# Two-layer transformer trunk with mixed attention heads, gated unit and FFN

A Trainium2 kernel in Tile, and a series of changes to it. Each change is traced through the code, then its result is given.

The kernel keeps the activations `xT` in SBUF and streams weight blocks of 128 rows through `raw` tiles; `split` turns each block into a high part `wH` and a low part `wL`, and `three` multiplies them with `hH`/`hL` or `gH`/`gL` on TensorE. After each block `boundary()` runs the functions queued for that block number in `pe_q`, `ev_q` and `lo_q`, then splits block b + 3, then runs `post_q`. Each layer has 44 blocks of input projections (attention heads, `v` and `U` units), 16 blocks of `w_out`, and three groups of FFN blocks. PSUM tiles come from `pp`, `sp` and `tp` with two slots per tag; `tp` serves the norms, transposes, attention outputs and `rs_ps` under tag `t`. The code is traced inside `tc.manual_schedule()`, so block numbers fix the order in which each engine meets its work, and tile accesses give the waits between engines.

## The inputs

The reference program's inputs, by name, type and shape:

~~~text
x: float32 [1, 256, 2048]
norm_mix: float32 [2, 2048]
w_in: float32 [2, 2048, 5632]
lambda_q1: float32 [2, 64]
lambda_k1: float32 [2, 64]
lambda_q2: float32 [2, 64]
lambda_k2: float32 [2, 64]
diff_subln: float32 [2, 128]
sgu_ln_g: float32 [2, 512]
sgu_ln_b: float32 [2, 512]
sgu_w: float32 [2, 4, 128, 128]
sgu_b: float32 [2, 4, 128]
w_out: float32 [2, 2048, 2048]
norm_ffn: float32 [2, 2048]
w_up: float32 [2, 2048, 11264]
conv_w: float32 [2, 3, 11264]
conv_b: float32 [2, 11264]
w_down: float32 [2, 5632, 2048]
norm_final: float32 [2048]
~~~

## The kernel

This version passes the check below.

~~~python
import math
from collections import defaultdict
from contextlib import ExitStack
import numpy as np
import concourse.bass as bass
import concourse.tile as tile
from concourse import mybir
from concourse._compat import with_exitstack
F32 = mybir.dt.float32
F32R = mybir.dt.float32r
AF = mybir.ActivationFunctionType
ALU = mybir.AluOpType
D = 2048
S = 256
L = 2
NA, NB, NC_ = 6, 6, 4
FFN = 5632
EPS = 1e-6
KT = D // 128
FT = FFN // 128
GROUPS = (16, 16, 12)
NEG = -1.0e30
COL = {"qa": 0, "ka": 768, "va": 1536, "qb": 2304, "kb": 3072, "vb": 3840, "u": 4608, "v": 5120}
UNITS = [
    ("V", "vb", 0, 512), ("V", "vb", 512, 256),
    ("H", "b", 0), ("V", "va", 0, 512),
    ("H", "b", 1), ("V", "va", 512, 256),
    ("H", "b", 2), ("H", "a", 0), ("H", "b", 3), ("H", "a", 1), ("H", "b", 4), ("H", "a", 2), ("H", "b", 5),
    ("H", "a", 3), ("H", "a", 4), ("H", "a", 5),
    ("V", "v", 0, 512), ("U", 0), ("U", 1),
]
MIX = [("b", h) for h in range(NB)] + [("a", h) for h in range(NA)] + [("c", h) for h in range(NC_)]
MIX_ROW = {"a": 0, "b": NA * 128, "c": (NA + NB) * 128}
def in_blocks():
    out = []
    for u in UNITS:
        if u[0] == "V":
            c0, n = COL[u[1]] + u[2], u[3]
            kk = 2048 // n
            out += [("V", c0, n, k, kk) for k in range(0, KT, kk)]
        elif u[0] == "H":
            out += [("T", COL["q" + u[1]] + 128 * u[2]), ("T", COL["k" + u[1]] + 128 * u[2])]
        else:
            out += [("T", COL["u"] + 256 * u[1]), ("T", COL["u"] + 256 * u[1] + 128)]
    return out
@with_exitstack
def trunk(ctx, tc, x, w_in, w_out, w_up, w_dn, w_dn3, gains, subln, lam_v, ln, sgu_w, sgu_b, conv, rope, amask, bmask,
          ident_d, out):
    nc = tc.nc
    MM = nc.tensor.matmul
    ACT = nc.scalar.activation
    TT = nc.vector.tensor_tensor
    STT = nc.vector.scalar_tensor_tensor
    PTT = nc.gpsimd.tensor_tensor
    const = ctx.enter_context(tc.tile_pool(name="const", bufs=1))
    lay = ctx.enter_context(tc.tile_pool(name="lay", bufs=1))
    big = ctx.enter_context(tc.tile_pool(name="big", bufs=1))
    wr_p = ctx.enter_context(tc.tile_pool(name="wr", bufs=3))
    wh_p = ctx.enter_context(tc.tile_pool(name="wh", bufs=3))
    wl_p = ctx.enter_context(tc.tile_pool(name="wl", bufs=3))
    tmp = ctx.enter_context(tc.tile_pool(name="tmp", bufs=2))
    vp = ctx.enter_context(tc.tile_pool(name="vp", bufs=1))
    pp = ctx.enter_context(tc.tile_pool(name="pp", bufs=2, space=bass.MemoryType.PSUM))
    sp = ctx.enter_context(tc.tile_pool(name="sp", bufs=2, space=bass.MemoryType.PSUM))
    tp = ctx.enter_context(tc.tile_pool(name="tp", bufs=2, space=bass.MemoryType.PSUM))
    xT = big.tile([128, KT, S], F32, name="xT")
    hH = big.tile([128, KT, S], F32R, name="hH")
    hL = big.tile([128, KT, S], F32R, name="hL")
    gH = big.tile([128, KT, S], F32R, name="gH")
    gL = big.tile([128, KT, S], F32R, name="gL")
    gain_t = const.tile([128, 2 * L + 1, KT], F32, name="gain_t")
    subln_t = const.tile([128, L], F32, name="subln_t")
    nlam = const.tile([128, L], F32, name="nlam")
    am = const.tile([128, 384], F32, name="am")
    bm = const.tile([128, 256], F32, name="bm")
    ident = const.tile([128, 128], F32, name="ident")
    ones = const.tile([128, 128], F32, name="ones")
    eps_t = const.tile([128, 1], F32, name="eps_t")
    kz = [[const.tile([128, S], F32, name=f"kz{i}{j}") for j in range(2)] for i in range(2)]
    accs = {}
    rstd_b = const.tile([128, S], F32, name="rstd_b")
    rstd_t = const.tile([128, 2], F32, name="rstd_t")
    blocks = []
    for l in range(L):
        for i in range(len(in_blocks())):
            blocks.append(w_in[l, i])
        for i in range(16):
            blocks.append(w_out[l, i])
        f0 = 0
        for g, n in enumerate(GROUPS):
            for i in range(2 * f0, 2 * (f0 + n)):
                blocks.append(w_up[l, i])
            for i in range(16):
                blocks.append(w_dn[l, g, i] if n == 16 else w_dn3[l, i])
            f0 += n
    NBLK = len(blocks)
    raw, wH, wL = {}, {}, {}
    def load(i, part=None):
        if i >= NBLK:
            return
        n = blocks[i].shape[-1]
        if i not in raw:
            raw[i] = wr_p.tile([128, 2048], F32, tag="raw", name="raw")
        c = slice(0, n) if part is None else part
        nc.sync.dma_start(out=raw[i][:, c], in_=blocks[i][:, c])
    def split(i, part=None):
        if i >= NBLK:
            return
        n = blocks[i].shape[-1]
        r = raw[i]
        if i not in wH:
            wH[i] = wh_p.tile([128, 2048], F32R, tag="wh", name="wh")
            wL[i] = wl_p.tile([128, 2048], F32R, tag="wl", name="wl")
        c = slice(0, n) if part is None else part
        nc.scalar.copy(wH[i][:, c], r[:, c])
        TT(wL[i][:, c], r[:, c], wH[i].bitcast(F32)[:, c], op=ALU.subtract)
        if c.stop == n:
            raw.pop(i)
            load(i + 3)
    pe_q, ev_q, lo_q, post_q = (defaultdict(list) for _ in range(4))
    cur = [0]
    def boundary():
        b = cur[0]
        for q in (pe_q, ev_q, lo_q):
            for f in q.pop(b, []):
                f()
        split(b + 3)
        for f in post_q.pop(b, []):
            f()
        cur[0] = b + 1
    def three(ps, wh, wl, ah, al, start, stop, flip=False):
        trip = ((wh, ah), (wh, al), (wl, ah))
        for j, (a, b) in enumerate(trip):
            if flip:
                a, b = b, a
            MM(ps, lhsT=a, rhs=b, start=start and j == 0, stop=stop and j == 2)
    def prep1(l_idx, e):
        g = gain_t[:, l_idx, e:e + 1]
        ACT(hH[:, e, :], xT[:, e, :], AF.Copy, scale=g)
        STT(hL[:, e, :], in0=xT[:, e, :], scalar=g, in1=hH.bitcast(F32)[:, e, :], op0=ALU.mult, op1=ALU.subtract)
    def prep(l_idx, d, first, sq=True):
        xs = xT[:, d:d + 2, :]
        for e in (d, d + 1):
            prep1(l_idx, e)
        if sq:
            squares(xs, first)
    def squares(xs, first):
        if first:
            accs[0] = tmp.tile([128, 2, S], F32, tag="e", name="acc")
            ACT(accs[0], xs, AF.Square)
        else:
            sq = tmp.tile([128, 2, S], F32, tag="sh", name="sq")
            ACT(sq, xs, AF.Square)
            PTT(accs[0], accs[0], sq, op=ALU.add)
    def norm_pe(tok):
        ps = tp.tile([128, 512], F32, tag="t", name="nps")
        for j in range(2):
            MM(ps[:, :S], lhsT=ones, rhs=accs[0][:, j, :], start=j == 0, stop=j == 1)
        if tok:
            for t in range(2):
                for j in range(2):
                    MM(ps[:, S + 2 * t:S + 2 * t + 1], lhsT=accs[0][:, j, 128 * t:128 * t + 128], rhs=ones[:, :1],
                       start=j == 0, stop=j == 1)
        return ps
    def norm_post(ps, tok):
        sd = tmp.tile([128, S], F32, tag="qk", name="sd")
        if tok:
            sdt = tmp.tile([128, 2], F32, tag="tiny", bufs=6, name="sdt")
            ACT(sdt, ps[:, S:S + 4:2], AF.Sqrt, scale=1.0 / D, bias=eps_t[:, :1])
            nc.vector.reciprocal(rstd_t, sdt)
        ACT(sd, ps[:, :S], AF.Sqrt, scale=1.0 / D, bias=eps_t[:, :1])
        nc.vector.reciprocal(rstd_b, sd)
    def sched_norm(b, tok, extra=None):
        box = {}
        pe_q[b].append(lambda: box.update(ps=norm_pe(tok)))
        def ev():
            norm_post(box["ps"], tok)
            if extra:
                extra()
        ev_q[b].append(ev)
    P = {}
    def layer_params(l):
        P["ln"] = lay.tile([128, 2, NC_], F32, tag="ln", name="ln_t")
        nc.sync.dma_start(out=P["ln"], in_=ln[l])
        P["wm"] = lay.tile([128, NC_, 128], F32, tag="wm", name="wm")
        nc.sync.dma_start(out=P["wm"], in_=sgu_w[l])
        P["bs"] = lay.tile([128, NC_, 128], F32, tag="bs", name="bs")
        nc.sync.dma_start(out=P["bs"], in_=sgu_b[l].partition_broadcast(128))
        P["conv"] = lay.tile([128, 2 * FT, 4], F32, tag="conv", name="conv_t")
        nc.sync.dma_start(out=P["conv"], in_=conv[l])
        for h in range(NC_):
            nc.gpsimd.affine_select(out=P["wm"][:, h, :], in_=P["wm"][:, h, :], pattern=[[1, 128]],
                                    compare_op=ALU.is_ge, fill=0.0, base=0, channel_multiplier=-1)
    def load_rope():
        P["rope"] = lay.tile([128, 4, S], F32, tag="rope", name="rope_t")
        nc.sync.dma_start(out=P["rope"], in_=rope)
    def scale_rope():
        for j in (2, 3, 0, 1):
            PTT(P["rope"][:, j, :], P["rope"][:, j, :], rstd_b, op=ALU.mult)
    def setup():
        nc.sync.dma_start(out=ident, in_=ident_d)
        nc.sync.dma_start(out=subln_t, in_=subln)
        lv = tmp.tile([128, L, 2, 2, 64], F32, tag="qk", name="lv")
        nc.sync.dma_start(out=lv, in_=lam_v.partition_broadcast(128))
        nc.sync.dma_start(out=am, in_=amask)
        nc.sync.dma_start(out=bm, in_=bmask)
        nc.gpsimd.memset(ones, 1.0)
        nc.gpsimd.memset(eps_t, EPS)
        for i in range(2):
            nc.gpsimd.memset(kz[i][0][64:, :], 0.0)
            nc.gpsimd.memset(kz[i][1][:64, :], 0.0)
        return lv
    def setup_lam(lv):
        pr = tmp.tile([128, L, 2, 64], F32, tag="sh", name="pr")
        TT(pr, lv[:, :, :, 0, :], lv[:, :, :, 1, :], op=ALU.mult)
        dots = tmp.tile([128, L, 2], F32, tag="tiny", bufs=6, name="dots")
        nc.vector.reduce_sum(dots, pr, axis=mybir.AxisListType.X)
        ex = tmp.tile([128, L, 2], F32, tag="tiny", bufs=6, name="ex")
        ACT(ex, dots, AF.Exp)
        for l in range(L):
            li = 0.8 - 0.6 * math.exp(-0.3 * l)
            STT(nlam[:, l:l + 1], in0=ex[:, l, 1:2], scalar=-li, in1=ex[:, l, 0:1], op0=ALU.add, op1=ALU.subtract)
            nc.vector.tensor_scalar(subln_t[:, l:l + 1], subln_t[:, l:l + 1], 1.0 - li, None, op0=ALU.mult)
    vt = {}
    SWAP_A = [(i + 16) % 32 for i in range(32)]
    SWAP_B = [(i + 8) % 16 if i < 16 else i for i in range(32)]
    BATCH = 3
    ob = {}
    ss = {}
    def rope_ev(ps, kind, swap):
        r = P["rope"]
        o = 0 if kind == "a" else 2
        C = r[:, o, :].unsqueeze(1).to_broadcast([128, 2, S])
        Sg = r[:, o + 1, :].unsqueeze(1).to_broadcast([128, 2, S])
        qk = tmp.tile([128, 2, S], F32, tag="qk", name="qk")
        sh = tmp.tile([128, 2, S], F32, tag="sh", name="sh")
        nc.vector.stream_shuffle(sh, ps[:, 0, :], mask=swap)
        PTT(sh, sh, Sg, op=ALU.mult)
        TT(qk, ps[:, 0, :].rearrange("p (a b) -> p a b", a=2), C, op=ALU.mult)
        return qk, sh
    def scores(q, k):
        s = sp.tile([128, 512], F32, tag="s", name="s")
        MM(s[:, 0:128], lhsT=q[:, 0:128], rhs=k[:, 0:128], start=True, stop=True)
        MM(s[:, 128:384], lhsT=q[:, 128:256], rhs=k, start=True, stop=True)
        return s
    SEG = ((0, 128), (128, 384))
    def softmax(ss_, mask, scale, l):
        n = len(ss_)
        e = tmp.tile([128, 2, 384], F32, tag="e", name="e")
        m = tmp.tile([128, 2, 2], F32, tag="tiny", bufs=6, name="m")
        for i, s in enumerate(ss_):
            for t, (a, b) in enumerate(SEG):
                nc.vector.tensor_tensor_reduce(e[:, i, a:b], s[:, a:b], mask[t], scale=1.0, scalar=-3.0e38,
                                               op0=ALU.add, op1=ALU.max, accum_out=m[:, i, t:t + 1])
        nc.vector.tensor_scalar(m[:, :n, :], m[:, :n, :], -scale, None, op0=ALU.mult)
        for i in range(n):
            for t, (a, b) in enumerate(SEG):
                ACT(e[:, i, a:b], e[:, i, a:b], AF.Exp, scale=scale, bias=m[:, i, t:t + 1], accum_out=l[:, i, t:t + 1])
        return e
    def transposes(e):
        ps = tp.tile([128, 512], F32, tag="t", name="pt_ps")
        for j in range(3):
            nc.tensor.transpose(ps[:, 128 * j:128 * j + 128], e[:, 128 * j:128 * j + 128], ident)
        return ps
    def pt_ev(ps):
        pt = tmp.tile([128, 384], F32, tag="pt", name="pt")
        nc.scalar.copy(pt, ps[:, :384])
        return pt
    def put_hi(pos, src):
        nc.scalar.copy(gH[:, pos, :], src)
    def put_lo(pos, src):
        TT(gL[:, pos, :], src, gH.bitcast(F32)[:, pos, :], op=ALU.subtract)
    def head_a(h, b, ps):
        st = {}
        pos = MIX.index(("a", h))
        sc = 128.0 ** -0.5
        def ev():
            qk, sh = rope_ev(ps, "a", SWAP_A)
            st["qk"], st["sh"] = qk, sh
        ev_q[b].append(ev)
        post_q[b].append(lambda: TT(st["qk"], st["qk"], st["sh"], op=ALU.add))
        b += 1
        pe_q[b + 1].append(lambda: st.update(s=scores(st["qk"][:, 0, :], st["qk"][:, 1, :])))
        def soft():
            r = tmp.tile([128, 2, 2], F32, tag="tiny", bufs=6, name="r")
            e = softmax([st["s"]], (am[:, 0:128], am[:, 128:384]), sc, r)
            nc.vector.reciprocal(r[:, 0, :], r[:, 0, :])
            for t, (a, c) in enumerate(SEG):
                ACT(e[:, 0, a:c], e[:, 0, a:c], AF.Copy, scale=r[:, 0, t:t + 1])
            st["e"] = e[:, 0, :]
        post_q[b + 1].append(soft)
        pe_q[b + 3].append(lambda: st.update(t=transposes(st["e"])))
        ev_q[b + 3].append(lambda: st.update(pt=pt_ev(st["t"])))
        def pv():
            o = tp.tile([128, 512], F32, tag="t", name="o_ps")
            v = vt["va"]
            MM(o[:, :256], lhsT=v[:, 0, 128 * h:128 * h + 128], rhs=st["pt"][:, 0:256], start=True, stop=False)
            MM(o[:, 128:256], lhsT=v[:, 1, 128 * h:128 * h + 128], rhs=st["pt"][:, 256:384], start=False, stop=True)
            st["o"] = o
        pe_q[b + 4].append(pv)
        ev_q[b + 4].append(lambda: put_hi(pos, st["o"][:, :S]))
        lo_q[b + 4].append(lambda: put_lo(pos, st["o"][:, :S]))
    def head_b(l, h, b, ps):
        st = {}
        pos = MIX.index(("b", h))
        sc = 64.0 ** -0.5
        def ev():
            st["qk"], st["sh"] = rope_ev(ps, "b", SWAP_B)
        ev_q[b].append(ev)
        def add():
            qk, sh = st["qk"], st["sh"]
            k1, k2 = kz[h % 2]
            TT(qk[:, 0, :], qk[:, 0, :], sh[:, 0, :], op=ALU.add)
            TT(k1[:64, :], qk[:64, 1, :], sh[:64, 1, :], op=ALU.add)
            TT(k2[64:, :], qk[64:, 1, :], sh[64:, 1, :], op=ALU.add)
            st["q"] = qk[:, 0, :]
        post_q[b].append(add)
        b += 1
        pe_q[b + 1].append(lambda: st.update(s=[scores(st["q"], k) for k in kz[h % 2]]))
        def soft():
            j = h % BATCH
            if j == 0:
                ss["t"] = tmp.tile([128, 2 * BATCH], F32, tag="ss", bufs=2, name="ss")
                ss["r"] = tmp.tile([128, 2 * BATCH], F32, tag="ssr", bufs=2, name="ssr")
            st["ss"], st["r"] = ss["t"], ss["r"]
            r = tmp.tile([128, 2, 2], F32, tag="tiny", bufs=6, name="lb")
            e = softmax(st["s"], (bm[:, 128:256], bm), sc, r)
            nc.vector.reciprocal(st["r"][:, 2 * j:2 * j + 2], r[:, 0, :])
            nc.vector.reciprocal(r[:, 1, :], r[:, 1, :])
            STT(r[:, 0, :], in0=r[:, 0, :], scalar=nlam[:, l:l + 1], in1=r[:, 1, :], op0=ALU.mult, op1=ALU.mult)
            for t, (a, c) in enumerate(SEG):
                STT(e[:, 0, a:c], in0=e[:, 1, a:c], scalar=r[:, 0, t:t + 1], in1=e[:, 0, a:c], op0=ALU.mult, op1=ALU.add)
            st["e"] = e[:, 0, :]
        post_q[b + 1].append(soft)
        pe_q[b + 3].append(lambda: st.update(t=transposes(st["e"])))
        ev_q[b + 3].append(lambda: st.update(pt=pt_ev(st["t"])))
        def pv():
            o = tp.tile([128, 512], F32, tag="t", name="ob_ps")
            v, pt = vt["vb"], st["pt"]
            cs = slice(128 * h, 128 * h + 128)
            MM(o[:, 0:128], lhsT=pt[:, 0:128], rhs=v[:, 0, cs], start=True, stop=True)
            MM(o[:, 128:256], lhsT=pt[:, 128:256], rhs=v[:, 0, cs], start=True, stop=False)
            MM(o[:, 128:256], lhsT=pt[:, 256:384], rhs=v[:, 1, cs], start=False, stop=True)
            st["o"] = o
        pe_q[b + 4].append(pv)
        def oev():
            o = tmp.tile([128, 2, 128], F32, tag="ob", bufs=BATCH + 1, name="ob")
            sq = tmp.tile([128, 2, 128], F32, tag="sh", name="sqo")
            for t in range(2):
                i = 2 * (h % BATCH) + t
                ACT(sq[:, t, :], st["o"][:, 128 * t:128 * t + 128], AF.Square, scale=st["r"][:, i:i + 1],
                    accum_out=st["ss"][:, i:i + 1])
            nc.scalar.copy(o, st["o"][:, :256].rearrange("p (a b) -> p a b", a=2))
            ob[h] = o
        ev_q[b + 4].append(oev)
        if h % BATCH == BATCH - 1:
            hs = list(range(h - BATCH + 1, h + 1))
            def rs():
                r = st["ss"]
                ACT(r, r, AF.Sqrt, scale=1.0 / 128, bias=eps_t[:, :1])
                nc.vector.reciprocal(r, r)
                TT(r, r, st["r"], op=ALU.mult)
                for j, g in enumerate(hs):
                    for t in range(2):
                        ACT(ob[g][:, t, :], ob[g][:, t, :], AF.Copy, scale=r[:, 2 * j + t:2 * j + t + 1])
            post_q[b + 4].append(rs)
            for j, g in enumerate(hs):
                def tr(g=g):
                    z = tp.tile([128, 512], F32, tag="t", name="z_ps")
                    for t in range(2):
                        nc.tensor.transpose(z[:, 128 * t:128 * t + 128], ob[g][:, t, :], ident)
                    ob[g] = z
                def zev(g=g):
                    z = ob[g]
                    p = MIX.index(("b", g))
                    ACT(gH[:, p, :], z[:, :S], AF.Copy, scale=subln_t[:, l:l + 1])
                def zpost(g=g):
                    z = ob.pop(g)
                    p = MIX.index(("b", g))
                    STT(gL[:, p, :], in0=z[:, :S], scalar=subln_t[:, l:l + 1], in1=gH.bitcast(F32)[:, p, :], op0=ALU.mult,
                        op1=ALU.subtract)
                pe_q[b + 6 + j].append(tr)
                ev_q[b + 6 + j].append(zev)
                lo_q[b + 6 + j].append(zpost)
    def sgu_bias(b):
        st = {}
        def rows():
            rs = tp.tile([128, 512], F32, tag="t", name="rs_ps")
            MM(rs, lhsT=ones, rhs=P["wm"].rearrange("p a b -> p (a b)"), start=True, stop=True)
            st["rs"] = rs
        pe_q[b].append(rows)
        def bias():
            for g in range(NC_):
                STT(P["bs"][:, g, :], in0=st["rs"][:, 128 * g:128 * g + 128], scalar=P["ln"][:, 1, g:g + 1],
                    in1=P["bs"][:, g, :], op0=ALU.mult, op1=ALU.add)
        ev_q[b].append(bias)
    def sgu(b, ps):
        st = {}
        def gel():
            vn = vp.tile([128, 2, 512], F32, tag="vn", name="vn")
            vt["vn"] = vn
            mv = tmp.tile([128, 2, 2], F32, tag="tiny", bufs=6, name="mv")
            for t in range(2):
                ACT(vn[:, t, :], ps[:, t, :], AF.Gelu, scale=rstd_t[:, t:t + 1])
                bs = tmp.tile([128, 6], F32, tag="tiny6", bufs=2, name="bs6")
                nc.vector.bn_stats(bs, vn[:, t, :])
                nc.vector.bn_aggr(mv[:, t, :], bs)
            sd = tmp.tile([128, 2], F32, tag="tiny", bufs=6, name="sdc")
            ACT(sd, mv[:, :, 1], AF.Sqrt, bias=eps_t[:, :1])
            nc.vector.reciprocal(sd, sd)
            for t in range(2):
                nc.vector.tensor_scalar(vn[:, t, :], vn[:, t, :], mv[:, t, 0:1], sd[:, t:t + 1], op0=ALU.subtract,
                                        op1=ALU.mult)
        post_q[b].append(gel)
        def ymm():
            st["y"] = []
            for j in range(2):
                y = sp.tile([128, 512], F32, tag="s", name="y_ps")
                for g in range(2):
                    for c in range(2):
                        o = 256 * g + 128 * c
                        MM(y[:, o:o + 128], lhsT=vt["vn"][:, c, 128 * (2 * j + g):128 * (2 * j + g) + 128],
                           rhs=P["wm"][:, 2 * j + g, :], start=True, stop=True)
                st["y"].append(y)
        pe_q[b + 2].append(ymm)
        def yev():
            for j in range(2):
                for g in range(2):
                    STT(vt["vn"][:, j, 256 * g:256 * g + 256].rearrange("p (c i) -> p c i", c=2),
                        in0=st["y"][j][:, 256 * g:256 * g + 256].rearrange("p (c i) -> p c i", c=2),
                        scalar=P["ln"][:, 0, 2 * j + g:2 * j + g + 1],
                        in1=P["bs"][:, 2 * j + g, :].unsqueeze(1).to_broadcast([128, 2, 128]), op0=ALU.mult, op1=ALU.add)
        ev_q[b + 2].append(yev)
    def u_unit(j, b, ps):
        def ev():
            u = tmp.tile([128, 2, S], F32, tag="qk", name="u")
            TT(u, ps[:, 0, :].rearrange("p (a b) -> p a b", a=2), rstd_b.unsqueeze(1).to_broadcast([128, 2, S]), op=ALU.mult)
            ACT(u, u, AF.Gelu)
            TT(u, u, vt["vn"][:, j, :].rearrange("p (a b) -> p a b", a=2), op=ALU.mult)
            p = MIX.index(("c", 2 * j))
            nc.scalar.copy(gH[:, p:p + 2, :], u)
            TT(gL[:, p:p + 2, :], u, gH.bitcast(F32)[:, p:p + 2, :], op=ALU.subtract)
        ev_q[b].append(ev)
    def t_unit(act):
        ps = pp.tile([128, 2, 512], F32, tag="p", name="ps")
        for j in range(2):
            b = cur[0]
            wh, wl = wH.pop(b), wL.pop(b)
            for k in range(KT):
                c = slice(128 * k, 128 * k + 128)
                three(ps[:, 0, 256 * j:256 * j + 256], wh[:, c], wl[:, c], hH[:, k, :], hL[:, k, :], k == 0, k == KT - 1)
            if j == 1:
                act(b, ps)
            boundary()
    def v_unit(name, c0, n):
        ps = pp.tile([128, 2, 512], F32, tag="p", name="psv")
        kk = 2048 // n
        for k0 in range(0, KT, kk):
            b = cur[0]
            wh, wl = wH.pop(b), wL.pop(b)
            for k in range(kk):
                c = slice(n * k, n * k + n)
                for t in range(2):
                    ts = slice(128 * t, 128 * t + 128)
                    three(ps[:, t, :n], wh[:, c], wl[:, c], hH[:, k0 + k, ts], hL[:, k0 + k, ts], k0 + k == 0,
                          k0 + k == KT - 1, flip=True)
            if k0 + kk == KT:
                if name == "v":
                    sgu(b, ps)
                else:
                    def ev():
                        if c0 == 0:
                            vt[name] = vp.tile([128, 2, 768], F32, tag=name, name=name)
                        for t in range(2):
                            ACT(vt[name][:, t, c0:c0 + n], ps[:, t, :n], AF.Copy, scale=rstd_t[:, t:t + 1])
                    ev_q[b].append(ev)
            boundary()
    def down(nk, after, tail=None):
        for d in range(0, KT, 2):
            if tail and d == KT - 2:
                for e in (d, d + 1):
                    ps = pp.tile([128, 2, 512], F32, tag="p", name="pse")
                    b = cur[0]
                    wh, wl = wH.pop(b), wL.pop(b)
                    for k in range(nk):
                        c = slice(128 * k, 128 * k + 128)
                        three(ps[:, 0, :S], wh[:, c], wl[:, c], gH[:, k, :], gL[:, k, :], k == 0, k == nk - 1)
                    ev_q[b].append(lambda e=e, ps=ps: tail(e, ps[:, 0, :S]))
                    boundary()
                break
            ps = pp.tile([128, 2, 512], F32, tag="p", name="psd")
            for kh in range(2):
                b = cur[0]
                wh, wl = wH.pop(b), wL.pop(b)
                n = nk // 2
                for k in range(n):
                    kk = kh * n + k
                    for j in range(2):
                        c = slice(128 * (2 * k + j), 128 * (2 * k + j) + 128)
                        three(ps[:, j, :S], wh[:, c], wl[:, c], gH[:, kk, :], gL[:, kk, :], kk == 0, kk == nk - 1)
                if kh == 1:
                    def ev(d=d, ps=ps):
                        TT(xT[:, d:d + 2, :], xT[:, d:d + 2, :], ps[:, :, :S], op=ALU.add)
                        if after:
                            after(d)
                    ev_q[b].append(ev)
                boundary()
    def ffn_pair(l, f, slot):
        def act(b, ps):
            st = {}
            def ev():
                up = tmp.tile([128, 2, S], F32, tag="qk", name="up")
                TT(up, ps[:, 0, :].rearrange("p (a b) -> p a b", a=2), rstd_b.unsqueeze(1).to_broadcast([128, 2, S]),
                   op=ALU.mult)
                st["up"] = up
            def rest():
                cv, up = P["conv"], st["up"]
                c = tmp.tile([128, 2, S], F32, tag="sh", name="c")
                for j in range(2):
                    q = 2 * f + j
                    ACT(c[:, j, :], up[:, j, :], AF.Identity, scale=cv[:, q, 2:3], bias=cv[:, q, 3:4])
                for j in range(2):
                    q = 2 * f + j
                    STT(c[:, j, 1:], in0=up[:, j, :S - 1], scalar=cv[:, q, 1:2], in1=c[:, j, 1:], op0=ALU.mult, op1=ALU.add)
                    STT(c[:, j, 2:], in0=up[:, j, :S - 2], scalar=cv[:, q, 0:1], in1=c[:, j, 2:], op0=ALU.mult, op1=ALU.add)
                ACT(c[:, 0, :], c[:, 0, :], AF.Silu)
                TT(c[:, 0, :], c[:, 0, :], c[:, 1, :], op=ALU.mult)
                put_hi(slot, c[:, 0, :])
                put_lo(slot, c[:, 0, :])
            ev_q[b].append(ev)
            post_q[b].append(rest)
        t_unit(act)
    def final_norm(n):
        g = 2 * L
        sq15 = tmp.tile([128, S], F32, tag="pt", name="sq15")
        sd = tmp.tile([128, 2], F32, tag="tiny", bufs=6, name="sdf")
        def gain(e):
            ACT(xT[:, e, :], xT[:, e, :], AF.Copy, scale=gain_t[:, g, e:e + 1])
        def fin(d):
            squares(xT[:, d:d + 2, :], d == 0)
            gain(d)
            gain(d + 1)
        def tail(e, ps):
            TT(xT[:, e, :], xT[:, e, :], ps, op=ALU.add)
            if e == KT - 2:
                sq = tmp.tile([128, S], F32, tag="sh", name="sq14")
                ACT(sq, xT[:, e, :], AF.Square)
                PTT(accs[0][:, 0, :], accs[0][:, 0, :], sq, op=ALU.add)
                gain(e)
                ACT(sd[:, 0:1], eps_t, AF.Sqrt)
            else:
                ACT(sq15, xT[:, e, :], AF.Square)
        down(n, fin, tail)
        sums = [tp.tile([128, 512], F32, tag="t", name="fin0"), sp.tile([128, 512], F32, tag="s", name="fin1")]
        parts = [accs[0][:, 0, :], accs[0][:, 1, :], sq15]
        for i, a in enumerate(parts):
            for t in range(2):
                MM(sums[t][:, :1], lhsT=a[:, 128 * t:128 * t + 128], rhs=ones[:, :1], start=i == 0, stop=i == 2)
        for t in range(2):
            ACT(sd[:, t:t + 1], sums[t][:, :1], AF.Sqrt, scale=1.0 / D, bias=eps_t[:, :1])
        gain(KT - 1)
        nc.vector.reciprocal(sd, sd)
        dg = tmp.tile([128, 2, 128], F32, tag="qk", name="dg")
        r = tp.tile([128, 512], F32, tag="t", name="rfin")
        for t in range(2):
            nc.vector.tensor_scalar(dg[:, t, :], ident, sd[:, t:t + 1], None, op0=ALU.mult)
            MM(r[:, 128 * t:128 * t + 128], lhsT=ones, rhs=dg[:, t, :], start=True, stop=True)
        d = 0
        for m in (1, 1, 2, 2, 2, 2, 2, 2, 2):
            xs = xT[:, d:d + m, :]
            TT(xs, xs, r[:, :S].unsqueeze(1).to_broadcast([128, m, S]), op=ALU.mult)
            nc.sync.dma_start(out=out[:, d:d + m, :], in_=xs)
            d += m
    with tc.manual_schedule():
        def ldx(d, n=2):
            nc.sync.dma_start(out=xT[:, d:d + n, :], in_=x[:, d:d + n, :])
        ch = [slice(512 * q, 512 * q + 512) for q in range(4)]
        ldx(0, 1)
        nc.sync.dma_start(out=gain_t, in_=gains)
        load(0, ch[0])
        ldx(1, 1)
        load(0, ch[1])
        ldx(2)
        load(0, ch[2])
        load(0, ch[3])
        ldx(4)
        load(1)
        ldx(6)
        ldx(8)
        ldx(10)
        load(2)
        ldx(12)
        ldx(14)
        for q in range(4):
            prep1(0, q)
            split(0, ch[q])
        load_rope()
        def sq(*ds):
            for d in ds:
                squares(xT[:, d:d + 2, :], d == 0)
        prep(0, 4, False, sq=False)
        sq(0, 2)
        split(1)
        for d in (6, 8, 10):
            prep(0, d, False, sq=False)
        sq(4, 6)
        split(2)
        for d in (12, 14):
            prep(0, d, False, sq=False)
        sq(8, 10)
        lv = setup()
        post_q[0].append(lambda: sq(12, 14))
        post_q[4].append(lambda: layer_params(0))
        post_q[4].append(lambda: setup_lam(lv))
        sched_norm(3, True, scale_rope)
        for l in range(L):
            sgu_bias(cur[0] + 7)
            for u in UNITS:
                if u[0] == "V":
                    v_unit(u[1], u[2], u[3])
                elif u[0] == "H":
                    if u[1] == "a":
                        t_unit(lambda b, ps: head_a(u[2], b, ps))
                    else:
                        t_unit(lambda b, ps: head_b(l, u[2], b, ps))
                else:
                    t_unit(lambda b, ps: u_unit(u[1], b, ps))
            down(KT, lambda d: prep(2 * l + 1, d, d == 0))
            sched_norm(cur[0], False)
            f = 0
            for g, n in enumerate(GROUPS):
                for i in range(n):
                    ffn_pair(l, f, i)
                    f += 1
                if g == 1 and l + 1 < L:
                    pass
                last = g == len(GROUPS) - 1
                if not last:
                    down(n, None)
                elif l + 1 < L:
                    layer_params(l + 1)
                    load_rope()
                    down(n, lambda d: prep(2 * l + 2, d, d == 0))
                    sched_norm(cur[0], True, scale_rope)
                else:
                    final_norm(n)
def _rope(dim):
    rot = dim // 4
    inv = (1.0 / (np.float32(500000.0) ** (np.arange(0, rot, 2, dtype=np.float32) / np.float32(rot)))).astype(np.float32)
    ang = np.arange(S, dtype=np.float32)[:, None] * inv[None, :]
    return np.cos(ang).astype(np.float32).T, np.sin(ang).astype(np.float32).T
def _constants():
    rope = np.zeros((128, 4, S), np.float32)
    rope[:, 0] = 1.0
    rope[:, 2] = 1.0
    c, s = _rope(128)
    rope[0:16, 0], rope[16:32, 0] = c, c
    rope[0:16, 1], rope[16:32, 1] = -s, s
    c, s = _rope(64)
    for o in (0, 64):
        rope[o:o + 8, 2], rope[o + 8:o + 16, 2] = c, c
        rope[o:o + 8, 3], rope[o + 8:o + 16, 3] = -s, s
    i, j = np.arange(S)[:, None], np.arange(S)[None, :]
    causal = i >= j
    n = (causal & (i - j <= 128)).astype(np.int64) + (causal & ((i - j) % 4 == 0)) + (causal & ((i - j) % 16 == 0))
    fa = np.where(n > 0, np.log(np.maximum(n, 1)) * math.sqrt(128.0), NEG).astype(np.float32)
    fb = np.where(causal, 0.0, NEG).astype(np.float32)
    pack = lambda m: np.ascontiguousarray(np.concatenate([m[:128, :128], m[128:, :]], axis=1))
    return rope, pack(fa), np.ascontiguousarray(fb[128:]), np.eye(128, dtype=np.float32)
def _layout(a):
    x = np.ascontiguousarray(a["x"].reshape(S, KT, 128).transpose(2, 1, 0))
    w = a["w_in"].reshape(L, KT, 128, -1)
    blk = []
    for b in in_blocks():
        if b[0] == "T":
            blk.append(w[:, :, :, b[1]:b[1] + 128].transpose(0, 2, 1, 3).reshape(L, 128, 2048))
        else:
            _, c0, n, k, kk = b
            blk.append(w[:, k:k + kk, :, c0:c0 + n].transpose(0, 2, 1, 3).reshape(L, 128, 2048))
    w_in = np.ascontiguousarray(np.stack(blk, axis=1))
    def pairs(rows, nk):
        m = rows.reshape(nk, 128, KT // 2, 2, 128).reshape(2, nk // 2, 128, KT // 2, 2, 128)
        return m.transpose(3, 0, 2, 1, 4, 5).reshape(KT, 128, -1)
    order = np.concatenate([MIX_ROW[t] + 128 * h + np.arange(128) for t, h in MIX])
    w_out = np.ascontiguousarray(np.stack([pairs(a["w_out"][l][order], KT) for l in range(L)]))
    up = a["w_up"].reshape(L, KT, 128, 2, FT, 128)
    w_up = np.ascontiguousarray(up.transpose(0, 4, 3, 2, 1, 5).reshape(L, 2 * FT, 128, 2048))
    dn = a["w_down"]
    w_dn = np.ascontiguousarray(np.stack([np.stack([pairs(dn[l][2048 * g:2048 * g + 2048], 16) for g in range(2)])
                                          for l in range(L)]))
    w_dn3 = np.stack([pairs(dn[l][4096:], 12) for l in range(L)])
    ends = dn[L - 1][4096:, D - 256:].reshape(12, 128, 2, 128).transpose(2, 1, 0, 3)
    w_dn3[L - 1, KT - 2:] = ends.reshape(2, 128, 1536)
    gains = np.stack([a["norm_mix"][0], a["norm_ffn"][0], a["norm_mix"][1], a["norm_ffn"][1], a["norm_final"]])
    gains = np.ascontiguousarray(gains.reshape(2 * L + 1, KT, 128).transpose(2, 0, 1))
    subln = np.ascontiguousarray(a["diff_subln"].T)
    lam = np.ascontiguousarray(np.stack([np.stack([a["lambda_q1"], a["lambda_k1"]], 1),
                                         np.stack([a["lambda_q2"], a["lambda_k2"]], 1)], 1))
    ln = np.ascontiguousarray(np.stack([a["sgu_ln_g"], a["sgu_ln_b"]], 1).reshape(L, 2, NC_, 128).transpose(0, 3, 1, 2))
    sgu_w = np.ascontiguousarray(a["sgu_w"].transpose(0, 3, 1, 2))
    cw = np.concatenate([a["conv_w"], a["conv_b"][:, None]], axis=1).reshape(L, 4, 2, FT, 128)
    conv = np.ascontiguousarray(cw.transpose(0, 4, 3, 2, 1).reshape(L, 128, 2 * FT, 4))
    rope, am, bm, ident = _constants()
    return [x, w_in, w_out, w_up, w_dn, w_dn3, gains, subln, lam, ln, sgu_w, np.ascontiguousarray(a["sgu_b"]), conv, rope,
            am, bm, ident]
_NAMES = ["x", "w_in", "w_out", "w_up", "w_dn", "w_dn3", "gains", "subln", "lam", "ln", "sgu_w", "sgu_b", "conv", "rope",
          "amask", "bmask", "ident"]
def kernel(**inputs):
    import concourse.bacc as _bacc
    import concourse.tile as _tile
    from concourse.bass_utils import run_bass_kernel_spmd as _run
    vals = _layout({k: np.asarray(v) for k, v in inputs.items()})
    nc = _bacc.Bacc("TRN2", target_bir_lowering=False, num_devices=1)
    arrays, args = {}, []
    for name, v in zip(_NAMES, vals):
        arrays[f"in_{name}"] = v
        args.append(nc.dram_tensor(f"in_{name}", v.shape, mybir.dt.from_np(v.dtype), kind="ExternalInput").ap())
    args.append(nc.dram_tensor("out_0", (128, KT, S), F32, kind="ExternalOutput").ap())
    with _tile.TileContext(nc) as tc:
        trunk(tc, *args)
    r = _run(nc, [arrays], core_ids=[0])
    return np.ascontiguousarray(r.results[0]["out_0"].transpose(2, 1, 0).reshape(1, S, D))
~~~

## The check

Each version is built for the chip and then run in the instruction-level simulator with its race detector on. The run must end, and the outputs must be finite and agree with the reference within bounds. A version can fail by a data race (a PSUM bank conflict among them), a semaphore race, a deadlock, NaN or inf, wrong values, a read of memory that it has not written, or a refusal by the build. The simulator fills memory that was never written with NaN and refuses most reads of bytes that still belong to an earlier tile. Tile gives a tile its slot at its first write; tiles of one tag take their slots in the order in which the code first writes them, while other ready work may be reordered; a deadlock over slots is found when the kernel is built.

## Change 1, to the kernel above

~~~diff
--- before.py
+++ after.py
@@ -412,6 +412,16 @@
                 nc.vector.tensor_scalar(vn[:, t, :], vn[:, t, :], mv[:, t, 0:1], sd[:, t:t + 1], op0=ALU.subtract,
                                         op1=ALU.mult)
         post_q[b].append(gel)
+        def rows():
+            rs = tp.tile([128, 512], F32, tag="t", name="rs_ps")
+            MM(rs, lhsT=ones, rhs=P["wm"].rearrange("p a b -> p (a b)"), start=True, stop=True)
+            st["rs"] = rs
+        pe_q[b].append(rows)
+        def bias():
+            for g in range(NC_):
+                STT(P["bs"][:, g, :], in0=st["rs"][:, 128 * g:128 * g + 128], scalar=P["ln"][:, 1, g:g + 1],
+                    in1=P["bs"][:, g, :], op0=ALU.mult, op1=ALU.add)
+        ev_q[b].append(bias)
         def ymm():
             st["y"] = []
             for j in range(2):
~~~

The change adds to `sgu` the `rows` matmul and the `bias` update that `sgu_bias` also contains, queued on the last block of the `v` unit. Two things are to be checked: whether `P["bs"]` receives the row-sum term exactly once per layer before `yev` reads it, and whether `rs_ps` can take a `t` slot of `tp` beside the other tiles of that boundary.

`sgu_bias(cur[0] + 7)` still stands in the layer loop, so in layer 0 block 7 runs `rows` and `bias`: each `P["bs"][:, g, :]` becomes itself plus the row sum of `P["wm"]` times `P["ln"][:, 1, g:g + 1]`. The `v` unit covers blocks 36 to 39, so the new copies run at boundary 39. `P["wm"]` is unchanged, and `in1=P["bs"][:, g, :]` is the updated tile. `yev` reads `P["bs"]` in `ev_q[41]`, after both updates, so it reads the row-sum term twice. Layer 1 repeats this with its own tiles.

At boundary 38 `z_ps` and an `o_ps` hold the two `t` slots, and `zpost` and `put_lo` read them there for the last time. `pe_q[39]` then holds the transposes of head a5, followed by `rows`: `pt_ps` and `rs_ps` fit the two slots, read by `pt_ev` and `bias`.

The build therefore goes through, and the gate in `yev` carries one row-sum term too many, so the outputs are wrong.

Verdict: it gives wrong values.

Result: the version gave wrong values.

~~~text
output 0 (1, 256, 2048): relative error 6.291e-02 (under 2e-2 is asked for); farthest at (0, 123, 387): -0.5129368305206299 for -1.6949074268341064
~~~

## Change 2, to the kernel above

~~~diff
--- before.py
+++ after.py
@@ -643,7 +643,18 @@
                     down(n, lambda d: prep(2 * l + 2, d, d == 0))
                     sched_norm(cur[0], True, scale_rope)
                 else:
-                    final_norm(n)
+                    def fin(d):
+                        squares(xT[:, d:d + 2, :], d == 0)
+                        for e in (d, d + 1):
+                            ACT(xT[:, e, :], xT[:, e, :], AF.Copy, scale=gain_t[:, 2 * L, e:e + 1])
+                    down(n, fin)
+        ps = norm_pe(False)
+        norm_post(ps, False)
+        for d in range(0, KT, 2):
+            eng = nc.gpsimd if d % 6 == 4 else nc.vector
+            eng.tensor_tensor(xT[:, d:d + 2, :], xT[:, d:d + 2, :], rstd_b.unsqueeze(1).to_broadcast([128, 2, S]),
+                              op=ALU.mult)
+            nc.sync.dma_start(out=out[:, d:d + 2, :], in_=xT[:, d:d + 2, :])
 def _rope(dim):
     rot = dim // 4
     inv = (1.0 / (np.float32(500000.0) ** (np.arange(0, rot, 2, dtype=np.float32) / np.float32(rot)))).astype(np.float32)
~~~

The change replaces the call of `final_norm` by a plain `down(n, fin)`, followed by `norm_pe`, `norm_post` and a loop that scales and stores `xT`. Two things are to be checked: whether `accs[0]` sums the squares of every unscaled `xT` column before `norm_pe` reads it, and whether the last blocks of `w_dn3[L - 1]` have the layout that `down` slices.

`down` traces `ev` on the second block of each pair: `xT[:, d:d + 2, :]` is added to, then `fin(d)` calls `squares` before the two `ACT` copies that apply the gain. The eight calls run d = 0 to 14; d = 0 creates `accs[0]` and the other seven add into it with `PTT`. `norm_pe(False)` is traced after `down` returns, so it sums every column before scaling. This place holds.

`_layout` still overwrites `w_dn3[L - 1, KT - 2:]` with `ends`. There slot m of block 14 + e holds row tile m for column tile 14 + e. The plain loop in `down` multiplies slot `2 * k + j` of block 14 + `kh` by `gH[:, 6 * kh + k, :]` and adds it to column tile 14 + j. Slot 1 of block 14 is row tile 1 of column 14, yet it meets `gH` tile 0 and goes to column 15.

Only slot 0 of block 14 and slot 11 of block 15 match, 2 of 24. Shapes agree, so nothing is refused; column tiles 14 and 15 are wrong, and their squares enter `rstd_b` for all columns.

Verdict: it gives wrong values.

Result: the version gave wrong values.

~~~text
output 0 (1, 256, 2048): relative error 1.503e-01 (under 2e-2 is asked for); farthest at (0, 232, 2047): 4.112999439239502 for -2.5487680435180664
~~~

## Change 3, to the kernel above

~~~diff
--- before.py
+++ after.py
@@ -25,9 +25,10 @@
     ("V", "vb", 0, 512), ("V", "vb", 512, 256),
     ("H", "b", 0), ("V", "va", 0, 512),
     ("H", "b", 1), ("V", "va", 512, 256),
-    ("H", "b", 2), ("H", "a", 0), ("H", "b", 3), ("H", "a", 1), ("H", "b", 4), ("H", "a", 2), ("H", "b", 5),
-    ("H", "a", 3), ("H", "a", 4), ("H", "a", 5),
-    ("V", "v", 0, 512), ("U", 0), ("U", 1),
+    ("H", "b", 2), ("H", "a", 0), ("H", "b", 3), ("V", "v", 0, 512),
+    ("H", "b", 4), ("H", "a", 1), ("H", "b", 5),
+    ("H", "a", 2), ("H", "a", 3), ("H", "a", 4), ("H", "a", 5),
+    ("U", 0), ("U", 1),
 ]
 MIX = [("b", h) for h in range(NB)] + [("a", h) for h in range(NA)] + [("c", h) for h in range(NC_)]
 MIX_ROW = {"a": 0, "b": NA * 128, "c": (NA + NB) * 128}
@@ -272,6 +273,7 @@
         TT(gL[:, pos, :], src, gH.bitcast(F32)[:, pos, :], op=ALU.subtract)
     def head_a(h, b, ps):
         st = {}
+        d = 0 if h == NA - 1 else 1
         pos = MIX.index(("a", h))
         sc = 128.0 ** -0.5
         def ev():
@@ -279,7 +281,7 @@
             st["qk"], st["sh"] = qk, sh
         ev_q[b].append(ev)
         post_q[b].append(lambda: TT(st["qk"], st["qk"], st["sh"], op=ALU.add))
-        b += 1
+        b += d
         pe_q[b + 1].append(lambda: st.update(s=scores(st["qk"][:, 0, :], st["qk"][:, 1, :])))
         def soft():
             r = tmp.tile([128, 2, 2], F32, tag="tiny", bufs=6, name="r")
@@ -382,18 +384,6 @@
                 pe_q[b + 6 + j].append(tr)
                 ev_q[b + 6 + j].append(zev)
                 lo_q[b + 6 + j].append(zpost)
-    def sgu_bias(b):
-        st = {}
-        def rows():
-            rs = tp.tile([128, 512], F32, tag="t", name="rs_ps")
-            MM(rs, lhsT=ones, rhs=P["wm"].rearrange("p a b -> p (a b)"), start=True, stop=True)
-            st["rs"] = rs
-        pe_q[b].append(rows)
-        def bias():
-            for g in range(NC_):
-                STT(P["bs"][:, g, :], in0=st["rs"][:, 128 * g:128 * g + 128], scalar=P["ln"][:, 1, g:g + 1],
-                    in1=P["bs"][:, g, :], op0=ALU.mult, op1=ALU.add)
-        ev_q[b].append(bias)
     def sgu(b, ps):
         st = {}
         def gel():
@@ -412,6 +402,16 @@
                 nc.vector.tensor_scalar(vn[:, t, :], vn[:, t, :], mv[:, t, 0:1], sd[:, t:t + 1], op0=ALU.subtract,
                                         op1=ALU.mult)
         post_q[b].append(gel)
+        def rows():
+            rs = tp.tile([128, 512], F32, tag="t", name="rs_ps")
+            MM(rs, lhsT=ones, rhs=P["wm"].rearrange("p a b -> p (a b)"), start=True, stop=True)
+            st["rs"] = rs
+        pe_q[b].append(rows)
+        def bias():
+            for g in range(NC_):
+                STT(P["bs"][:, g, :], in0=st["rs"][:, 128 * g:128 * g + 128], scalar=P["ln"][:, 1, g:g + 1],
+                    in1=P["bs"][:, g, :], op0=ALU.mult, op1=ALU.add)
+        ev_q[b].append(bias)
         def ymm():
             st["y"] = []
             for j in range(2):
@@ -422,7 +422,7 @@
                         MM(y[:, o:o + 128], lhsT=vt["vn"][:, c, 128 * (2 * j + g):128 * (2 * j + g) + 128],
                            rhs=P["wm"][:, 2 * j + g, :], start=True, stop=True)
                 st["y"].append(y)
-        pe_q[b + 2].append(ymm)
+        pe_q[b + 3].append(ymm)
         def yev():
             for j in range(2):
                 for g in range(2):
@@ -430,7 +430,7 @@
                         in0=st["y"][j][:, 256 * g:256 * g + 256].rearrange("p (c i) -> p c i", c=2),
                         scalar=P["ln"][:, 0, 2 * j + g:2 * j + g + 1],
                         in1=P["bs"][:, 2 * j + g, :].unsqueeze(1).to_broadcast([128, 2, 128]), op0=ALU.mult, op1=ALU.add)
-        ev_q[b + 2].append(yev)
+        ev_q[b + 3].append(yev)
     def u_unit(j, b, ps):
         def ev():
             u = tmp.tile([128, 2, S], F32, tag="qk", name="u")
@@ -475,19 +475,8 @@
                             ACT(vt[name][:, t, c0:c0 + n], ps[:, t, :n], AF.Copy, scale=rstd_t[:, t:t + 1])
                     ev_q[b].append(ev)
             boundary()
-    def down(nk, after, tail=None):
+    def down(nk, after):
         for d in range(0, KT, 2):
-            if tail and d == KT - 2:
-                for e in (d, d + 1):
-                    ps = pp.tile([128, 2, 512], F32, tag="p", name="pse")
-                    b = cur[0]
-                    wh, wl = wH.pop(b), wL.pop(b)
-                    for k in range(nk):
-                        c = slice(128 * k, 128 * k + 128)
-                        three(ps[:, 0, :S], wh[:, c], wl[:, c], gH[:, k, :], gL[:, k, :], k == 0, k == nk - 1)
-                    ev_q[b].append(lambda e=e, ps=ps: tail(e, ps[:, 0, :S]))
-                    boundary()
-                break
             ps = pp.tile([128, 2, 512], F32, tag="p", name="psd")
             for kh in range(2):
                 b = cur[0]
@@ -614,7 +603,6 @@
         post_q[4].append(lambda: setup_lam(lv))
         sched_norm(3, True, scale_rope)
         for l in range(L):
-            sgu_bias(cur[0] + 7)
             for u in UNITS:
                 if u[0] == "V":
                     v_unit(u[1], u[2], u[3])
@@ -643,7 +631,18 @@
                     down(n, lambda d: prep(2 * l + 2, d, d == 0))
                     sched_norm(cur[0], True, scale_rope)
                 else:
-                    final_norm(n)
+                    def fin(d):
+                        squares(xT[:, d:d + 2, :], d == 0)
+                        for e in (d, d + 1):
+                            ACT(xT[:, e, :], xT[:, e, :], AF.Copy, scale=gain_t[:, 2 * L, e:e + 1])
+                    down(n, fin)
+        ps = norm_pe(False)
+        norm_post(ps, False)
+        for d in range(0, KT, 2):
+            eng = nc.gpsimd if d % 6 == 4 else nc.vector
+            eng.tensor_tensor(xT[:, d:d + 2, :], xT[:, d:d + 2, :], rstd_b.unsqueeze(1).to_broadcast([128, 2, S]),
+                              op=ALU.mult)
+            nc.sync.dma_start(out=out[:, d:d + 2, :], in_=xT[:, d:d + 2, :])
 def _rope(dim):
     rot = dim // 4
     inv = (1.0 / (np.float32(500000.0) ** (np.arange(0, rot, 2, dtype=np.float32) / np.float32(rot)))).astype(np.float32)
@@ -688,9 +687,7 @@
     dn = a["w_down"]
     w_dn = np.ascontiguousarray(np.stack([np.stack([pairs(dn[l][2048 * g:2048 * g + 2048], 16) for g in range(2)])
                                           for l in range(L)]))
-    w_dn3 = np.stack([pairs(dn[l][4096:], 12) for l in range(L)])
-    ends = dn[L - 1][4096:, D - 256:].reshape(12, 128, 2, 128).transpose(2, 1, 0, 3)
-    w_dn3[L - 1, KT - 2:] = ends.reshape(2, 128, 1536)
+    w_dn3 = np.ascontiguousarray(np.stack([pairs(dn[l][4096:], 12) for l in range(L)]))
     gains = np.stack([a["norm_mix"][0], a["norm_ffn"][0], a["norm_mix"][1], a["norm_ffn"][1], a["norm_final"]])
     gains = np.ascontiguousarray(gains.reshape(2 * L + 1, KT, 128).transpose(2, 0, 1))
     subln = np.ascontiguousarray(a["diff_subln"].T)
~~~

The change moves the `v` unit earlier, puts the row-sum bias into `sgu`, shifts `ymm`, `yev` and the last `head_a`, and simplifies the final norm and `w_dn3`. Two things are to be checked: whether `z_ps`, `pt_ps` and `rs_ps` can share the two `t` slots without a circular wait, and whether the last `head_a` fills `gH` and `gL` before `down` reads them.

The `v` unit now covers blocks 22 to 25, and `pe_q[25]` holds three writers of tag `t` in this order: `tr` of head b1 (`z_ps`), `transposes` of head b3 (`pt_ps`), `rows` (`rs_ps`). `z_ps` keeps its slot until `zpost` on VectorE, traced behind `bias`. `pt_ps` has one reader, `pt_ev` on ScalarE; it and the `zev` in front of it need nothing traced behind `rows`. So `pt_ps` gives up its slot, `rows` writes `rs_ps`, `bias` reads it, and `zpost` follows. No wait points back.

The last `head_a` has its second block at 39 and `d` = 0: scores at 40, `transposes` at 42 beside one `o_ps`, then `pv`, `put_hi` and `put_lo` at 43. The second `u_unit` also fills its part at 43. `down` starts at block 44, after every write of `gH` and `gL`.

`yev` runs at 28 and the first `u_unit` at 41. Every `w_dn3` block now comes from `pairs`, the layout that the single loop in `down` slices.

Verdict: it passes the check.

Result: the version passed the check.

## Change 4, on top of change 3

This one passes the check and is taken as given; a later change starts from it.

~~~diff
--- before.py
+++ after.py
@@ -519,47 +519,6 @@
             ev_q[b].append(ev)
             post_q[b].append(rest)
         t_unit(act)
-    def final_norm(n):
-        g = 2 * L
-        sq15 = tmp.tile([128, S], F32, tag="pt", name="sq15")
-        sd = tmp.tile([128, 2], F32, tag="tiny", bufs=6, name="sdf")
-        def gain(e):
-            ACT(xT[:, e, :], xT[:, e, :], AF.Copy, scale=gain_t[:, g, e:e + 1])
-        def fin(d):
-            squares(xT[:, d:d + 2, :], d == 0)
-            gain(d)
-            gain(d + 1)
-        def tail(e, ps):
-            TT(xT[:, e, :], xT[:, e, :], ps, op=ALU.add)
-            if e == KT - 2:
-                sq = tmp.tile([128, S], F32, tag="sh", name="sq14")
-                ACT(sq, xT[:, e, :], AF.Square)
-                PTT(accs[0][:, 0, :], accs[0][:, 0, :], sq, op=ALU.add)
-                gain(e)
-                ACT(sd[:, 0:1], eps_t, AF.Sqrt)
-            else:
-                ACT(sq15, xT[:, e, :], AF.Square)
-        down(n, fin, tail)
-        sums = [tp.tile([128, 512], F32, tag="t", name="fin0"), sp.tile([128, 512], F32, tag="s", name="fin1")]
-        parts = [accs[0][:, 0, :], accs[0][:, 1, :], sq15]
-        for i, a in enumerate(parts):
-            for t in range(2):
-                MM(sums[t][:, :1], lhsT=a[:, 128 * t:128 * t + 128], rhs=ones[:, :1], start=i == 0, stop=i == 2)
-        for t in range(2):
-            ACT(sd[:, t:t + 1], sums[t][:, :1], AF.Sqrt, scale=1.0 / D, bias=eps_t[:, :1])
-        gain(KT - 1)
-        nc.vector.reciprocal(sd, sd)
-        dg = tmp.tile([128, 2, 128], F32, tag="qk", name="dg")
-        r = tp.tile([128, 512], F32, tag="t", name="rfin")
-        for t in range(2):
-            nc.vector.tensor_scalar(dg[:, t, :], ident, sd[:, t:t + 1], None, op0=ALU.mult)
-            MM(r[:, 128 * t:128 * t + 128], lhsT=ones, rhs=dg[:, t, :], start=True, stop=True)
-        d = 0
-        for m in (1, 1, 2, 2, 2, 2, 2, 2, 2):
-            xs = xT[:, d:d + m, :]
-            TT(xs, xs, r[:, :S].unsqueeze(1).to_broadcast([128, m, S]), op=ALU.mult)
-            nc.sync.dma_start(out=out[:, d:d + m, :], in_=xs)
-            d += m
     with tc.manual_schedule():
         def ldx(d, n=2):
             nc.sync.dma_start(out=xT[:, d:d + n, :], in_=x[:, d:d + n, :])
~~~

## Change 5, on top of change 4

~~~diff
--- before.py
+++ after.py
@@ -25,10 +25,9 @@
     ("V", "vb", 0, 512), ("V", "vb", 512, 256),
     ("H", "b", 0), ("V", "va", 0, 512),
     ("H", "b", 1), ("V", "va", 512, 256),
-    ("H", "b", 2), ("H", "a", 0), ("H", "b", 3), ("V", "v", 0, 512),
-    ("H", "b", 4), ("H", "a", 1), ("H", "b", 5),
-    ("H", "a", 2), ("H", "a", 3), ("H", "a", 4), ("H", "a", 5),
-    ("U", 0), ("U", 1),
+    ("H", "b", 2), ("H", "a", 0), ("H", "b", 3), ("H", "a", 1), ("H", "b", 4), ("H", "a", 2), ("H", "b", 5),
+    ("H", "a", 3), ("H", "a", 4), ("H", "a", 5),
+    ("V", "v", 0, 512), ("U", 0), ("U", 1),
 ]
 MIX = [("b", h) for h in range(NB)] + [("a", h) for h in range(NA)] + [("c", h) for h in range(NC_)]
 MIX_ROW = {"a": 0, "b": NA * 128, "c": (NA + NB) * 128}
@@ -273,7 +272,6 @@
         TT(gL[:, pos, :], src, gH.bitcast(F32)[:, pos, :], op=ALU.subtract)
     def head_a(h, b, ps):
         st = {}
-        d = 0 if h == NA - 1 else 1
         pos = MIX.index(("a", h))
         sc = 128.0 ** -0.5
         def ev():
@@ -281,7 +279,7 @@
             st["qk"], st["sh"] = qk, sh
         ev_q[b].append(ev)
         post_q[b].append(lambda: TT(st["qk"], st["qk"], st["sh"], op=ALU.add))
-        b += d
+        b += 1
         pe_q[b + 1].append(lambda: st.update(s=scores(st["qk"][:, 0, :], st["qk"][:, 1, :])))
         def soft():
             r = tmp.tile([128, 2, 2], F32, tag="tiny", bufs=6, name="r")
@@ -384,8 +382,18 @@
                 pe_q[b + 6 + j].append(tr)
                 ev_q[b + 6 + j].append(zev)
                 lo_q[b + 6 + j].append(zpost)
-    def sgu(b, ps):
-        st = {}
+    def sgu_bias(b, st):
+        def rows():
+            rs = tp.tile([128, 512], F32, tag="t", name="rs_ps")
+            MM(rs, lhsT=ones, rhs=P["wm"].rearrange("p a b -> p (a b)"), start=True, stop=True)
+            st["rs"] = rs
+        pe_q[b].append(rows)
+        def bias():
+            for g in range(NC_):
+                STT(P["bs"][:, g, :], in0=st["rs"][:, 128 * g:128 * g + 128], scalar=P["ln"][:, 1, g:g + 1],
+                    in1=P["bs"][:, g, :], op0=ALU.mult, op1=ALU.add)
+        ev_q[b].append(bias)
+    def sgu(b, ps, st):
         def gel():
             vn = vp.tile([128, 2, 512], F32, tag="vn", name="vn")
             vt["vn"] = vn
@@ -402,16 +410,6 @@
                 nc.vector.tensor_scalar(vn[:, t, :], vn[:, t, :], mv[:, t, 0:1], sd[:, t:t + 1], op0=ALU.subtract,
                                         op1=ALU.mult)
         post_q[b].append(gel)
-        def rows():
-            rs = tp.tile([128, 512], F32, tag="t", name="rs_ps")
-            MM(rs, lhsT=ones, rhs=P["wm"].rearrange("p a b -> p (a b)"), start=True, stop=True)
-            st["rs"] = rs
-        pe_q[b].append(rows)
-        def bias():
-            for g in range(NC_):
-                STT(P["bs"][:, g, :], in0=st["rs"][:, 128 * g:128 * g + 128], scalar=P["ln"][:, 1, g:g + 1],
-                    in1=P["bs"][:, g, :], op0=ALU.mult, op1=ALU.add)
-        ev_q[b].append(bias)
         def ymm():
             st["y"] = []
             for j in range(2):
@@ -422,7 +420,7 @@
                         MM(y[:, o:o + 128], lhsT=vt["vn"][:, c, 128 * (2 * j + g):128 * (2 * j + g) + 128],
                            rhs=P["wm"][:, 2 * j + g, :], start=True, stop=True)
                 st["y"].append(y)
-        pe_q[b + 3].append(ymm)
+        pe_q[b + 2].append(ymm)
         def yev():
             for j in range(2):
                 for g in range(2):
@@ -430,7 +428,7 @@
                         in0=st["y"][j][:, 256 * g:256 * g + 256].rearrange("p (c i) -> p c i", c=2),
                         scalar=P["ln"][:, 0, 2 * j + g:2 * j + g + 1],
                         in1=P["bs"][:, 2 * j + g, :].unsqueeze(1).to_broadcast([128, 2, 128]), op0=ALU.mult, op1=ALU.add)
-        ev_q[b + 3].append(yev)
+        ev_q[b + 2].append(yev)
     def u_unit(j, b, ps):
         def ev():
             u = tmp.tile([128, 2, S], F32, tag="qk", name="u")
@@ -455,6 +453,9 @@
     def v_unit(name, c0, n):
         ps = pp.tile([128, 2, 512], F32, tag="p", name="psv")
         kk = 2048 // n
+        st = {}
+        if name == "v":
+            sgu_bias(cur[0], st)
         for k0 in range(0, KT, kk):
             b = cur[0]
             wh, wl = wH.pop(b), wL.pop(b)
@@ -466,7 +467,7 @@
                           k0 + k == KT - 1, flip=True)
             if k0 + kk == KT:
                 if name == "v":
-                    sgu(b, ps)
+                    sgu(b, ps, st)
                 else:
                     def ev():
                         if c0 == 0:
~~~

The change moves the `v` unit back before the `U` units, fixes `head_a`'s offset at one, queues `sgu_bias` on the `v` unit's first block, and returns `ymm` and `yev` to `b + 2`. Two things are to be checked: whether `yev` updates `vt["vn"]` before `u_unit` reads it, and whether `rs_ps` gets a `t` slot without waiting on work behind `bias`.

The `v` unit covers blocks 36 to 39, so `sgu` gets `b` = 39 and queues `yev` on `ev_q[41]`. The first `u_unit` appends its `ev` to the same list two blocks later, so `yev` is traced first and updates `vt["vn"]` in time. This place holds.

`sgu_bias(cur[0], st)` queues `rows` on block 36. `pe_q[36]` already holds `tr` of head b3, queued at block 29 for 30 + 6, and `pv` of head a3, queued at block 31 for 32 + 4. `z_ps` and `o_ps` take both `t` slots, and `rows` needs a third.

The last reader of `z_ps` is `zpost` and that of `o_ps` is `put_lo`; both are in `lo_q[36]`, on VectorE. `bias` is in `ev_q[36]`, also on VectorE and traced before them. The Trainium skill, "PSUM — Partial Sum Buffer", calls that queue strict FIFO. So `rows` waits for `zpost` or `put_lo`, these wait behind `bias`, and `bias` waits for `rs_ps` from `rows`. Two slots held, none released: a deadlock.

Verdict: it deadlocks.

Result: the version deadlocked.

~~~text
DeadlockException: Deadlock detected!
Tile rs_ps_2527 (needed by I-2528, InstMatmult from kernel.py::388) is waiting for a slot of tag 't' of pool 'tp' (bufs=2); all of that tag's slots are held by o_ps_2524, z_ps_2521.
Tile raw_2541 (needed by I-2542, InstDMACopy from kernel.py::105) is waiting for a slot of tag 'raw' (without tag= or offset=, a tile's tag is its name) of pool 'wr' (bufs=3); all of that tag's slots are held by raw_2329, raw_2405, raw_2482.
If the tiles on a line above must be live at the same time, raise bufs= for their tag or give some of them another tag.
  line 676, in kernel: with _tile.TileContext(nc) as tc:
~~~

## Change 6, on top of change 3

~~~diff
--- before.py
+++ after.py
@@ -25,10 +25,9 @@
     ("V", "vb", 0, 512), ("V", "vb", 512, 256),
     ("H", "b", 0), ("V", "va", 0, 512),
     ("H", "b", 1), ("V", "va", 512, 256),
-    ("H", "b", 2), ("H", "a", 0), ("H", "b", 3), ("V", "v", 0, 512),
-    ("H", "b", 4), ("H", "a", 1), ("H", "b", 5),
-    ("H", "a", 2), ("H", "a", 3), ("H", "a", 4), ("H", "a", 5),
-    ("U", 0), ("U", 1),
+    ("H", "b", 2), ("H", "a", 0), ("H", "b", 3), ("H", "a", 1), ("H", "b", 4), ("H", "a", 2), ("H", "b", 5),
+    ("H", "a", 3), ("H", "a", 4), ("H", "a", 5),
+    ("V", "v", 0, 512), ("U", 0), ("U", 1),
 ]
 MIX = [("b", h) for h in range(NB)] + [("a", h) for h in range(NA)] + [("c", h) for h in range(NC_)]
 MIX_ROW = {"a": 0, "b": NA * 128, "c": (NA + NB) * 128}
@@ -273,7 +272,6 @@
         TT(gL[:, pos, :], src, gH.bitcast(F32)[:, pos, :], op=ALU.subtract)
     def head_a(h, b, ps):
         st = {}
-        d = 0 if h == NA - 1 else 1
         pos = MIX.index(("a", h))
         sc = 128.0 ** -0.5
         def ev():
@@ -281,7 +279,7 @@
             st["qk"], st["sh"] = qk, sh
         ev_q[b].append(ev)
         post_q[b].append(lambda: TT(st["qk"], st["qk"], st["sh"], op=ALU.add))
-        b += d
+        b += 1
         pe_q[b + 1].append(lambda: st.update(s=scores(st["qk"][:, 0, :], st["qk"][:, 1, :])))
         def soft():
             r = tmp.tile([128, 2, 2], F32, tag="tiny", bufs=6, name="r")
@@ -384,6 +382,18 @@
                 pe_q[b + 6 + j].append(tr)
                 ev_q[b + 6 + j].append(zev)
                 lo_q[b + 6 + j].append(zpost)
+    def sgu_bias(b):
+        st = {}
+        def rows():
+            rs = tp.tile([128, 512], F32, tag="t", name="rs_ps")
+            MM(rs, lhsT=ones, rhs=P["wm"].rearrange("p a b -> p (a b)"), start=True, stop=True)
+            st["rs"] = rs
+        pe_q[b].append(rows)
+        def bias():
+            for g in range(NC_):
+                STT(P["bs"][:, g, :], in0=st["rs"][:, 128 * g:128 * g + 128], scalar=P["ln"][:, 1, g:g + 1],
+                    in1=P["bs"][:, g, :], op0=ALU.mult, op1=ALU.add)
+        ev_q[b].append(bias)
     def sgu(b, ps):
         st = {}
         def gel():
@@ -402,16 +412,6 @@
                 nc.vector.tensor_scalar(vn[:, t, :], vn[:, t, :], mv[:, t, 0:1], sd[:, t:t + 1], op0=ALU.subtract,
                                         op1=ALU.mult)
         post_q[b].append(gel)
-        def rows():
-            rs = tp.tile([128, 512], F32, tag="t", name="rs_ps")
-            MM(rs, lhsT=ones, rhs=P["wm"].rearrange("p a b -> p (a b)"), start=True, stop=True)
-            st["rs"] = rs
-        pe_q[b].append(rows)
-        def bias():
-            for g in range(NC_):
-                STT(P["bs"][:, g, :], in0=st["rs"][:, 128 * g:128 * g + 128], scalar=P["ln"][:, 1, g:g + 1],
-                    in1=P["bs"][:, g, :], op0=ALU.mult, op1=ALU.add)
-        ev_q[b].append(bias)
         def ymm():
             st["y"] = []
             for j in range(2):
@@ -422,7 +422,7 @@
                         MM(y[:, o:o + 128], lhsT=vt["vn"][:, c, 128 * (2 * j + g):128 * (2 * j + g) + 128],
                            rhs=P["wm"][:, 2 * j + g, :], start=True, stop=True)
                 st["y"].append(y)
-        pe_q[b + 3].append(ymm)
+        pe_q[b + 2].append(ymm)
         def yev():
             for j in range(2):
                 for g in range(2):
@@ -430,7 +430,7 @@
                         in0=st["y"][j][:, 256 * g:256 * g + 256].rearrange("p (c i) -> p c i", c=2),
                         scalar=P["ln"][:, 0, 2 * j + g:2 * j + g + 1],
                         in1=P["bs"][:, 2 * j + g, :].unsqueeze(1).to_broadcast([128, 2, 128]), op0=ALU.mult, op1=ALU.add)
-        ev_q[b + 3].append(yev)
+        ev_q[b + 2].append(yev)
     def u_unit(j, b, ps):
         def ev():
             u = tmp.tile([128, 2, S], F32, tag="qk", name="u")
@@ -603,6 +603,7 @@
         post_q[4].append(lambda: setup_lam(lv))
         sched_norm(3, True, scale_rope)
         for l in range(L):
+            sgu_bias(cur[0] + 7)
             for u in UNITS:
                 if u[0] == "V":
                     v_unit(u[1], u[2], u[3])
~~~

The change restores the late `v` unit, the separate `sgu_bias(cur[0] + 7)`, the fixed offset in `head_a`, and `ymm` and `yev` at `b + 2`. Two things are to be checked: whether `layer_params` has loaded `P["bs"]` and masked `P["wm"]` before `sgu_bias` uses them in each layer, and whether `yev` writes `vt["vn"]` before the first `u_unit` reads it.

In layer 0 `layer_params(0)` sits in `post_q[4]`: it loads `P["bs"]` and `P["wm"]` and masks the latter with `affine_select`. `sgu_bias(cur[0] + 7)` queues on block 7, three boundaries later, and looks `P` up only when it runs. `layer_params(1)` is traced before the last `down` of layer 0; layer 1 starts at block 44 + 16 + 88 + 48 = 196, so its bias runs at 203 on the new tiles. Each layer calls `sgu_bias` once, and `rs_ps` is the only `t` tile of its boundary.

The `v` unit ends at block 39. `gel` writes `vt["vn"]` in `post_q[39]`, `ymm` reads it in `pe_q[41]`, and `yev` rewrites it in `ev_q[41]`. The first `u_unit` appends to `ev_q[41]` at block 41, behind the entry made at 39, so its read is traced after the write; the second reads at 43.

Head a5 ends at 35 and now puts its output at 40, before `down` reads `gH` from 44. No boundary from 7 to 40 holds more than two `t` tiles.

Verdict: it passes the check.

Result: the version passed the check.
